# A change to a kernel

A Trainium2 kernel in raw Bass. Each change is traced through the code before it is run; then its result is given, and at the end why.

## The inputs

From the reference program:

~~~python
D_MODEL = 1024
BATCH = 1
SEQ = 1024
DEPTH = 1
CHUNK = 64
Q_BLOCK = 128
HEAD_DIM = D_MODEL // 16
N_HEADS_DIFF = D_MODEL // 256
N_HEADS_SB = D_MODEL // 128
DIFF_QK_WIDTH = N_HEADS_DIFF * 2 * HEAD_DIM
DIFF_V_WIDTH = N_HEADS_DIFF * 2 * HEAD_DIM
SB_WIDTH = N_HEADS_SB * HEAD_DIM
N_BRANCHES = 2
IN_WIDTH = 2 * DIFF_QK_WIDTH + DIFF_V_WIDTH + 3 * SB_WIDTH + N_BRANCHES * D_MODEL
D_FF = ((8 * D_MODEL // 3 + 255) // 256) * 256
CONV_WIDTH = 3
N_BUCKETS = 32
MAX_DISTANCE = 128
NORM_EPS = 1e-6
kernel_name = "hybrid_diff_stickbreak_convffn_block"
_drawn_inputs = setup_inputs
def setup_inputs(seed: int = 0) -> dict:
    key = jax.random.key(seed)
    ks = jax.random.split(key, 20)
    f32 = jnp.float32
    nrm = lambda k, shape, s: jax.random.normal(k, shape, f32) * s
    return {
        "x": nrm(ks[0], (BATCH, SEQ, D_MODEL), 1.0),
        "norm_mix_g": 1.0 + nrm(ks[1], (DEPTH, D_MODEL), 0.02),
        "w_in": nrm(ks[2], (DEPTH, D_MODEL, IN_WIDTH), D_MODEL ** -0.5),
        "diff_lambda_q1": nrm(ks[3], (DEPTH, HEAD_DIM), 0.1),
        "diff_lambda_k1": nrm(ks[4], (DEPTH, HEAD_DIM), 0.1),
        "diff_lambda_q2": nrm(ks[5], (DEPTH, HEAD_DIM), 0.1),
        "diff_lambda_k2": nrm(ks[6], (DEPTH, HEAD_DIM), 0.1),
        "diff_subln_g": 1.0 + nrm(ks[7], (DEPTH, 2 * HEAD_DIM), 0.02),
        "rel_bias": nrm(ks[8], (N_BUCKETS, N_HEADS_DIFF), 0.5),
        "w_branch_diff": nrm(ks[9], (DEPTH, DIFF_V_WIDTH, D_MODEL), DIFF_V_WIDTH ** -0.5),
        "w_branch_sb": nrm(ks[10], (DEPTH, SB_WIDTH, D_MODEL), SB_WIDTH ** -0.5),
        "w_out": nrm(ks[11], (DEPTH, D_MODEL, D_MODEL), D_MODEL ** -0.5),
        "norm_ffn_g": 1.0 + nrm(ks[12], (DEPTH, D_MODEL), 0.02),
        "w_ffn_up": nrm(ks[13], (DEPTH, D_MODEL, 2 * D_FF), D_MODEL ** -0.5),
        "ffn_conv_w": nrm(ks[14], (DEPTH, CONV_WIDTH, D_FF), CONV_WIDTH ** -0.5),
        "ffn_conv_b": nrm(ks[15], (DEPTH, D_FF), 0.02),
        "w_ffn_down": nrm(ks[16], (DEPTH, D_FF, D_MODEL), D_FF ** -0.5),
        "norm_final_g": 1.0 + nrm(ks[17], (D_MODEL,), 0.02),
    }
def setup_inputs(seed=0):
    import zlib
    import numpy as np
    out = dict(_drawn_inputs(seed))
    spreads = {}
    factors = {'norm_mix_g': 2.876,
     'diff_lambda_q1': 4.769,
     'diff_lambda_k1': 3.463,
     'diff_lambda_q2': 8.0,
     'diff_subln_g': 6.245,
     'norm_ffn_g': 4.03,
     'ffn_conv_b': 5.586,
     'norm_final_g': 2.871}
    for name, (base, spread) in spreads.items():
        noise = np.random.default_rng([zlib.crc32(name.encode()), seed]).standard_normal(out[name].shape)
        drawn = base * np.exp(spread * noise) if base else spread * noise
        out[name] = __import__('jax').numpy.asarray(drawn.astype(out[name].dtype))
    for name, factor in factors.items():
        out[name] = (out[name] * factor).astype(out[name].dtype)
    return out
~~~

## The kernel

This version passes the check below. Parts that the changes do not touch are left out, as marked.

~~~python
from contextlib import ExitStack
import numpy as np
import concourse.bass as bass
from concourse import mybir
P = 128
D = 1024
S = 1024
KT = D // P
HD = D // 16
NPAIR = 4
CHUNK = 64
QK_W = 512
# ... lines 13 to 21 left out
STRIP = 256
# ... lines 23 to 37 left out
def build(nc, t, out):
    ctx = ExitStack()
    scopes = [ctx]
    def sb(name, shape, dtype=f32):
        return scopes[-1].enter_context(nc.sbuf_tensor(name, shape, dtype))
    def sem(name):
        return ctx.enter_context(nc.semaphore(name))
    class Scope:
        def __enter__(self):
            scopes.append(ExitStack())
        def __exit__(self, *_):
            scopes.pop().close()
    with ctx:
        PS = ctx.enter_context(nc.psum_tensor("PS", [P, 8, 512], f32))
        ident = sb("ident", [P, P])
# ... lines 53 to 59 left out
        g_sub_s = sb("g_sub_s", [P, 1])
# ... lines 61 to 63 left out
        eps = sb("eps", [P, 1])
# ... lines 65 to 76 left out
        y_s = scratch("y_s", [2 * NPAIR, P, S])
        rel_s = scratch("rel_s", [NPAIR, P * TW])
        bias_s = scratch("bias_s", [NPAIR, P, TW])
        class Slots:
            def __init__(self, name):
                self.loaded = [sem(f"{name}_loaded{i}") for i in range(2)]
                self.hi = sem(f"{name}_hi")
                self.lo = sem(f"{name}_lo")
        def slot_load(w, par, src, split=None):
            if split is not None:
                nc.sync.wait_ge(w.hi, split)
                nc.sync.wait_ge(w.lo, split)
            for view, ap in src:
                nc.sync.dma_start(view, ap).then_inc(w.loaded[par], 16)
        def slot_hi(w, par, arrivals, used=None):
            nc.scalar.wait_ge(w.loaded[par], arrivals)
            if used:
                nc.scalar.wait_ge(*used)
            nc.scalar.activation(WS[:, par, 0, :], RAW[:, par, :], ACT.Copy).then_inc(w.hi, 1)
        def slot_lo(w, par, split):
            nc.gpsimd.wait_ge(w.hi, split)
            nc.gpsimd.tensor_tensor(WS[:, par, 1, :], RAW[:, par, :],
                                    WS[:, par, 0, :].bitcast(f32), ALU.subtract).then_inc(w.lo, 1)
        def raw3(par, parts=KT):
            return RAW[:, par, :].rearrange("p (k c) -> p k c", k=parts)
        def slot_view(par, parts=KT):
            return WS[:, par, :, :].rearrange("p h (k c) -> p h k c", k=parts)
# ... lines 104 to 109 left out
        def block_mm(ws, b, x, o, kts):
            for n, k in enumerate(kts):
                wk = [ws[:, i, k, b * P:(b + 1) * P] for i in range(2)]
                for half in range(2):
                    last = mm3(PS[:, o + half, :], wk,
                               [x[i][:, k, half * 512:half * 512 + 512] for i in range(2)],
                               n == 0, n == len(kts) - 1)
            return last
        class Norm:
            def __init__(self, name, gain, xn, dst, junk_bank, banks_):
                self.sq, self.rms, self.rs = sem(f"{name}_sq"), sem(f"{name}_rms"), sem(f"{name}_rs")
                self.xn_ready, self.tr = sem(f"{name}_xn"), sem(f"{name}_tr")
                self.hi, self.lo = sem(f"{name}_hi"), sem(f"{name}_lo")
                self.gain, self.xn, self.dst, self.junk, self.banks = gain, xn, dst, junk_bank, banks_
            def square(self, x, b):
                if b:
                    nc.scalar.wait_ge(self.sq, b)
                nc.scalar.activation(banks(self.junk), x, ACT.Square,
                                     accum_out=ssq[:, b:b + 1]).then_inc(self.sq, 1)
            def root(self, half):
                nc.scalar.wait_ge(self.sq, 4 * half + 4)
                nc.scalar.activation(rms[:, 4 * half:4 * half + 4], ssq[:, 4 * half:4 * half + 4],
                                     ACT.Sqrt, bias=eps[:, 0:1], scale=1.0 / D).then_inc(self.rms, 1)
            def scale(self, half, x):
# ... lines 134 to 137 left out
                for b in range(4):
                    r = 4 * half + b
                    nc.vector.tensor_scalar(self.xn(r), x(r), rstd[:, r:r + 1], None,
                                            ALU.mult).then_inc(self.xn_ready, 1)
            def transpose(self, half):
                nb = len(self.banks)
                for k in range(KT):
# ... lines 145 to 147 left out
                    if n >= nb:
                        nc.tensor.wait_ge(self.lo, n - nb + 1)
                    for b in range(4):
                        last = nc.tensor.transpose(PS[:, self.banks[n % nb], b * P:(b + 1) * P],
                                                   self.xn(4 * half + b)[:, k * P:(k + 1) * P],
                                                   ident[:, :])
                    last.then_inc(self.tr, 1)
            def split_hi(self, half):
                for k in range(KT):
                    n = half * KT + k
                    nc.scalar.wait_ge(self.tr, n + 1)
                    nc.scalar.activation(self.dst[:, 0, k, half * 512:half * 512 + 512],
                                         PS[:, self.banks[n % len(self.banks)], :], ACT.Copy,
                                         scale=self.gain[:, k:k + 1]).then_inc(self.hi, 1)
            def split_lo(self, half):
                for k in range(KT):
                    n = half * KT + k
                    nc.vector.wait_ge(self.hi, n + 1)
                    nc.vector.scalar_tensor_tensor(
                        self.dst[:, 1, k, half * 512:half * 512 + 512],
# ... lines 168 to 176 stand in the diff
                RAW = sb("RAW", [P, 2, SLOT])
                w = Slots("w_in")
                w_in = t["w_in"][0].rearrange("(k p) c -> p k c", p=P)
                s_id = sem("st_identity")
                s_const = sem("st_const")
# ... lines 182 to 190 left out
                with Scope():
                    X1 = sb("X1", [P, KT, D])
                    rel_b = sb("rel_b", [NB, NPAIR])
                    onehot = sb("onehot", [NB, TW])
                    rel_w = sb("rel_w", [NB, NPAIR, P])
                    rel_rows = sb("rel_rows", [P, NPAIR, TW])
                    bias_tile = sb("bias_tile", [P, NPAIR, TW])
# ... lines 198 to 203 left out
                    with nc.Block() as block:
                        @block.sync
                        def _(sp):
# ... lines 207 to 216 left out
                            ):
                                sp.dma_start(ap, src).then_inc(s_const, 16)
# ... lines 219 to 230 left out
                        def _(act):
# ... lines 232 to 250 left out
                            nc.scalar.activation(suffix[:, :], suffix_f[:, :], ACT.Copy).then_inc(s_ca, 1)
                            nc.scalar.activation(prefix[:, :], suffix_f[:, :], ACT.Copy,
                                                 scale=-1.0, bias=1.0).then_inc(s_ca, 1)
                            nc.scalar.activation(ident_b[:, :], ident[:, :], ACT.Copy).then_inc(s_ca, 1)
                        @block.gpsimd
                        def _(pool):
                            pool.memset(ident[:, :], 0.0).then_inc(s_id, 1)
                            pool.memset(eps[:, :], EPS).then_inc(s_id, 1)
# ... lines 259 to 273 left out
                            pool.wait_ge(s_relld, 16 * NPAIR)
# ... lines 275 to 277 left out
                        def _(dve):
                            dve.wait_ge(s_relb, 32)
                            nc.vector.tensor_copy(rel_w[:, :, :], rel_b[:, :].rearrange("b (h a) -> b h a", a=1)
                                                  .to_broadcast((NB, NPAIR, P))).then_inc(s_cd, 1)
# ... lines 282 to 299 left out
                        def _(pe):
                            pe.wait_ge(s_relb, 32)
                            pe.wait_ge(s_cd, 1)
                            for h in range(NPAIR):
                                nc.tensor.matmul(PS[:, 2 + h, 0:TW], rel_w[:, h, :], onehot[:, :], start=True,
                                                 stop=True).then_inc(s_relmm, 1)
                            pe.wait_ge(s_id, 3)
                            pe.wait_ge(s_cd, 5)
                            for half in range(2):
                                norm.transpose(half)
# ... lines 310 to 328 left out
                VD = d_stack[3].rearrange("p (b h a d) -> p b h a d", b=KT, a=2, h=2)
# ... lines 330 to 345 left out
                with nc.Block() as block:
                    @block.sync
                    def _(sp):
                        with sp.Fori(0, NQ - 1) as i:
                            for par in range(2):
                                n = i * 2 + (2 + par)
                                slot_load(w, par, [(raw3(par), w_in[:, :, bass.ds(n * STRIP, STRIP)])], n - 1)
                        sp.wait_ge(s_st[0], 16 * 3)
                        diff_loads(sp, 0)
# ... lines 355 to 377 left out
                    def _(dve):
                        with dve.Fori(0, 2) as br:
                            for q in range(NQ):
                                par = q % 2
                                if q < 4:
                                    for b in range(2):
                                        dve.wait_ge(s_hi, br * EV + (2 * q + b + 1))
                                        at = b * 2 * S
                                        nc.vector.scalar_tensor_tensor(
                                            stage[par][:, at + S:at + 2 * S], banks(b),
                                            SCALE if q < 2 else 1.0, stage[par][:, at:at + S].bitcast(f32),
                                            ALU.mult, ALU.subtract).then_inc(s_lo, 1)
                                else:
                                    for b in range(KT):
                                        dve.wait_ge(s_hi, br * EV + (8 + (q - 4) * KT + b + 1))
                                        nc.vector.tensor_tensor(v_view(par)[:, 1, b], v_out(b % 4),
                                                                v_view(par)[:, 0, b].bitcast(f32),
                                                                ALU.subtract).then_inc(s_lo, 1)
                    @block.gpsimd
                    def _(pool):
                        def strips(br, last):
                            for q in range(NQ):
                                par = q % 2
                                if not (last and q == NQ - 1):
                                    slot_lo(w, 1 - par, br * NQ + (q + 2))
                                pool.wait_ge(s_lo, br * EV + DONE[q])
                                src = stage[par].rearrange("p (b s) -> p b s", b=2).bitcast(f32)
                                if q < 4:
                                    dst = qk_s[bass.ds(br * 8 + 2 * q, 2)].rearrange("b p h s -> p b (h s)")
                                else:
                                    dst = v_s[bass.ds(br, 1), :, 2 * (q - 4):2 * (q - 4) + 2, :]\
                                        .rearrange("a p b s -> p (a b) s")
                                pool.dma_start(dst, src).then_inc(s_st[par], 16)
                        strips(0, False)
                        strips(1, True)
                        for par in range(2):
                            pool.wait_ge(s_st[par], 16 * NQ)
                    @block.tensor
                    def _(pe):
                        with pe.Fori(0, 2) as br:
                            for q in range(NQ):
                                par = q % 2
                                ws = slot_view(par)
                                pe.wait_ge(w.lo, br * NQ + (q + 1))
                                if q < 4:
                                    for b in range(2):
                                        e = 2 * q + b
                                        pe.wait_ge(s_lo, br * EV + max(e - 1, 0))
                                        block_mm(ws, b, hx, 2 * b, range(KT)).then_inc(s_mm, 1)
                                else:
                                    for b in range(KT):
                                        pe.wait_ge(s_lo, br * EV + (8 + (q - 4) * KT + b - 1))
                                        for k in range(KT):
                                            last = mm3(PS[:, b % 4, 0:STRIP],
                                                       [hx[i][:, k, b * P:(b + 1) * P] for i in range(2)],
                                                       [ws[:, i, k, :] for i in range(2)], k == 0, k == KT - 1)
                                        last.then_inc(s_mm, 1)
# ... lines 435 to 440 left out
            d_st = [sem(f"at_d_stored{i}") for i in range(2)]
# ... lines 442 to 446 left out
            b_yt, b_y, b_st = sem("at_b_y_tmp"), sem("at_b_y"), sem("at_b_stored")
# ... lines 448 to 451 left out
            MR = sb("MR", [P, 6 * S], f32r)
            WG = sb("WG", [P, 2, 2, KT, P], f32r)
# ... lines 454 to 461 left out
            AT = MR[:, 0:4 * S].rearrange("p (h j q) -> p h j q", h=2, j=KT)
# ... lines 463 to 479 left out
            GB = 7
# ... lines 481 to 513 left out
            def y_rows(blk, a, b):
                return y_s[bass.ds(blk, 1), :, a:b].rearrange("i p s -> p (i s)")
            with nc.Block() as block:
                @block.sync
                def _(sp):
# ... lines 519 to 523 left out
                    def gate_steps(i, g):
                        if g - 1 in ends_at:
                            x = ends_at[g - 1]
                            sp.wait_ge(g_ev, i * NGH + (x + 1))
                            blk = i * -NPAIR + (15 - x // 2)
                            sp.dma_start(gate_s[bass.ds(blk, 1), :, (x % 2) * 512:(x % 2) * 512 + 512]
                                         .rearrange("a p s -> p (a s)"), GS[:, x % 2, :]).then_inc(g_st[x % 2], 16)
                            if x % 2:
                                b = x // 2 + 3
                                sp.wait_ge(g_lo, i * NPAIR + b)
                                sp.dma_start(RG[:, :, :], gate_cols(b, i)).then_inc(g_ld, 16)
                    def pair(i, more):
                        for g in range(ND):
                            gate_steps(i, g)
                            if g >= 4 and g % 2 == 0:
                                o = (g - 4) // 2
                                sp.wait_ge(d_oe, i * 4 + (o + 1))
# ... lines 541 to 546 stand in the diff
                                s = tiles[step - 3][0]
                                sp.wait_ge(b_y, i * 4 + (2 * s + 2))
                                sp.dma_start(y_rows(i + NPAIR, s * 512, (s + 1) * 512), YB[:, :]).then_inc(b_st, 16)
                        if more:
                            b_loads(sp, i + 1)
                    with sp.Fori(0, NPAIR - 1) as i:
# ... lines 553 to 559 stand in the diff
                @block.tensor
                def _(pe):
                    st, mh, ml, _ = d_stack
                    sst, smh, sml, _ = b_stack
                    def gates(i, g):
                        for x, k in units_at.get(g, []):
                            b, half = divmod(x, 2)
                            if k == 0:
                                pe.wait_ge(g_ev, i * NGH + x)
                                if half == 0:
                                    pe.wait_ge(g_lo, i * NPAIR + (b + 1))
                            last = mm3(PS[:, GB, :], [WG[:, b % 2, h, k, :] for h in range(2)],
                                       [hx[h][:, k, half * 512:half * 512 + 512] for h in range(2)],
                                       k == 0, k == KT - 1)
                            if k == KT - 1:
                                last.then_inc(g_mm, 1)
                    with pe.Fori(0, NPAIR) as i:
                        pe.wait_ge(d_ld, i * 176 + 176)
                        pe.wait_ge(b_y, i * 4)
                        for step in range(ND):
                            if step < NQB:
                                for n in range(2):
                                    if step:
                                        pe.wait_ge(d_ex, i * 16 + (2 * step + n - 1))
                                    for c in range(0, width(step), 512):
# ... lines 585 to 588 left out
                                        last = nc.tensor.matmul(score_view(n, c, e), q, ml[:, n, c:e],
                                                                start=False, stop=True)
                                    last.then_inc(d_sc, 1)
                            if step >= 4 and step % 2 == 0:
# ... lines 593 to 596 left out
                                for j in range(2 * g + 2):
                                    last = mm3(PS[:, 6, 0:G2], [VD[:, j, h].rearrange("p a d -> p (a d)")
                                                                for h in range(2)],
                                               [AT[:, h, j, :] for h in range(2)], j == 0, j == 2 * g + 1)
                                last.then_inc(d_o, 1)
                            if 2 <= step < NQB + 2:
                                qb = step - 2
                                pe.wait_ge(d_a, i * NQB + (qb + 1))
                                for x, js in enumerate(fulls[qb]):
# ... lines 606 to 608 left out
                                    for j in js:
                                        last = nc.tensor.transpose(
                                            PS[:, 4 + v % 2, (j - js[0]) * P:(j - js[0] + 1) * P],
                                            PR[:, qb % 2, 0, j * P:(j + 1) * P], ident[:, :])
                                    last.then_inc(d_tr, 1)
# ... lines 614 to 616 left out
                        for step in range(B0, NT + 2):
# ... lines 618 to 625 left out
                            if 0 <= step < NT:
# ... lines 627 to 631 left out
                                for h in range(2):
                                    last = nc.tensor.matmul(PS[:, 2 + a, c:], suffix[:, :],
# ... lines 634 to 636 left out
                                last.then_inc(b_ti, 1)
                            if 0 <= step + 4 < NT:
# ... lines 639 to 646 left out
                                last = nc.tensor.matmul(z, k, sml[:, a, s * 512 + c:(s + 1) * 512],
                                                        start=False, stop=True, skip_group_check=True)
                                r = j - 4 * s
                                if r >= 0:
                                    m = c if r == 3 else r * P
                                    e = (r + 1) * P
                                    last = nc.tensor.matmul(PS[:, a, m:e], ident_b[:, :],
                                                            neg_mask[:, 2 * P - (e - m):], start=False,
                                                            stop=True, skip_group_check=True)
                                last.then_inc(b_z, 1)
                            gates(i, ND + step - B0)
                            if step >= 2:
# ... lines 659 to 663 left out
                                for h in range(2):
                                    last = nc.tensor.matmul(
# ... lines 666 to 674 left out
                def _(act):
# ... lines 676 to 746 left out
                def _(dve):
                    with dve.Fori(0, NPAIR) as i:
                        for step in range(ND):
# ... lines 750 to 760 left out
                            if 1 <= step < NQB + 1:
# ... lines 762 to 767 left out
                                nc.vector.tensor_scalar(rlam[:, qb % 2:qb % 2 + 1], rinv[:, u + 1:u + 2],
                                                        lam[:, 0:1], None, ALU.mult).then_inc(d_rl, 1)
                                dve.wait_ge(d_rl, i * NQB + (qb + 1))
                                nc.vector.tensor_scalar(p[:, 1], p[:, 1], rlam[:, qb % 2:qb % 2 + 1],
                                                        None, ALU.mult).then_inc(d_p1, 1)
                                dve.wait_ge(d_p1, i * NQB + (qb + 1))
                                nc.vector.scalar_tensor_tensor(p[:, 0], p[:, 0], rinv[:, u:u + 1], p[:, 1],
                                                               ALU.mult, ALU.subtract).then_inc(d_a, 1)
                            if 2 <= step < NQB + 2:
                                qb = step - 2
                                for x, js in enumerate(fulls[qb]):
                                    v = tr_before[qb] + x
                                    at = AT[:, :, js[0]:js[-1] + 1, (qb % 2) * P:(qb % 2 + 1) * P]
                                    dve.wait_ge(d_th, i * NTR + (v + 1))
                                    nc.vector.tensor_tensor(
                                        at[:, 1], PS[:, 4 + v % 2, 0:len(js) * P]
                                        .rearrange("p (j q) -> p j q", q=P), at[:, 0].bitcast(f32),
                                        ALU.subtract).then_inc(d_tl, 1)
                        for step in range(B0, B1):
                            if 0 <= step < NT:
# ... lines 788 to 792 left out
                                nc.vector.tensor_tensor(WF[:, step % 2, c:], ZC[:, step % 4, c:],
                                                        PS[:, 2 + a, c:], ALU.subtract).then_inc(b_ar, 1)
# ... lines 795 to 823 left out
                            if 0 <= step - 3 < NT and tiles[step - 3][1] == 0:
                                s, j, a = tiles[step - 3]
                                dve.wait_ge(b_yt, i * 4 + (2 * s + a + 1))
                                if a == 0:
                                    dve.wait_ge(b_st, i * 32 + 16 * s)
# ... lines 829 to 832 left out
                def _(pool):
                    def gate_split_lo(slot, n):
                        pool.wait_ge(g_hi, n)
                        nc.gpsimd.tensor_tensor(WG[:, slot, 1], RG[:, :, :], WG[:, slot, 0].bitcast(f32),
                                                ALU.subtract).then_inc(g_lo, 1)
                    for n in range(2):
                        gate_split_lo(n, n + 1)
                    with pool.Fori(0, NPAIR) as i:
# ... lines 841 to 844 left out
                        for step in range(B0, NT + 4):
                            if 0 <= step - 1 < NT:
                                c = first_col(*tiles[step - 1][:2])
                                pool.wait_ge(b_wh, i * NT + step)
                                nc.gpsimd.tensor_tensor(
                                    WR[:, (step - 1) % 2, 1, c:], WF[:, (step - 1) % 2, c:],
                                    WR[:, (step - 1) % 2, 0, c:].bitcast(f32), ALU.subtract).then_inc(b_wl, 1)
                            if 0 <= step + 2 < NT:
                                c = first_col(*tiles[step + 2][:2])
                                pool.wait_ge(b_sh, i * NT + (step + 3))
                                nc.gpsimd.tensor_tensor(
                                    SPR[:, (step + 2) % 4, 1, c:], SP_[:, step % 2, c:],
                                    SPR[:, (step + 2) % 4, 0, c:].bitcast(f32),
                                    ALU.subtract).then_inc(b_sl, 1)
                            g = ND + step - B0
                            if g - 1 in ends_at and ends_at[g - 1] % 2:
                                b = ends_at[g - 1] // 2
                                gate_split_lo(b % 2, i * NPAIR + (b + 3))
        with Scope():
            X = sb("X", [P, KT, D])
            YH = sb("YH", [P, 2, KT, S], f32r)
# ... lines 866 to 868 left out
            wbd = t["w_branch_diff"][0].rearrange("(k p) c -> p k c", p=P)
            wbs = t["w_branch_sb"][0].rearrange("(k p) c -> p k c", p=P)
            w_out = t["w_out"][0].rearrange("(c b p) n -> p c b n", b=2, p=P)
            def branch_src(c, par):
                cols = slice(c * STRIP, (c + 1) * STRIP)
# ... lines 874 to 953 stand in the diff
            w_up = t["w_ffn_up"][0].rearrange("(k p) (z c) -> p k z c", p=P, z=2)
            w_dn = t["w_ffn_down"][0].rearrange("(c b p) n -> p c b n", b=2, p=P)
            raw4 = [RAW[:, i, :].rearrange("p (k z c) -> p k z c", k=KT, z=2) for i in range(2)]
            xn = GT[:, :, :, :].rearrange("p i z s -> p (i z) s")
            norm = Norm("ffn", g_ffn, lambda b: xn[:, b % 4, :], YH, 0, (2, 3, 4, 5, 6, 7))
# ... lines 959 to 962 left out
            def down(ws, act_par, o, o_read, mm_sem, first=0, last_e=16):
                for e in range(first, last_e):
                    sblk, half = divmod(e, 2)
                    nc.tensor.wait_ge(o_read, o + max(e - 3, 0))
                    for b in range(2):
                        last = mm3(PS[:, 4 + e % 4, :],
                                   [MR[:, act_par, b, h, sblk * P:(sblk + 1) * P] for h in range(2)],
                                   [ws[:, h, b, half * 512:half * 512 + 512] for h in range(2)],
                                   b == 0, b == 1)
                    last.then_inc(mm_sem, 1)
            def down_add(o, mm_sem, add_sem, first=0, last_e=16):
                for e in range(first, last_e):
                    sblk, half = divmod(e, 2)
# ... lines 976 to 981 stand in the diff
                    def gate_loads(B):
                        if B >= 2:
# ... lines 984 to 991 stand in the diff
                        if n in (1, 3, 5):
                            gate_loads(n + 1)
                            gate_loads(n + 2)
                    for n in range(2):
                        sp.wait_ge(w.lo, 7 + n)
# ... lines 997 to 1002 stand in the diff
                    def hi(B):
                        act.wait_ge(m_m, B + 1)
                        nc.scalar.activation(MR[:, B // 2 % 2, B % 2, 0, :], GT[:, B % 2, 0, :],
# ... lines 1006 to 1011 stand in the diff
                            hi(0)
                            slot_hi(w, 0, 64, (m_mm, 2))
                            hi(1)
                        else:
                            hi(2 * c)
                            hi(2 * c + 1)
                            if c < 3:
                                slot_hi(w, 1, 32 * (c + 1), (m_mm, 2 * c + 2))
                                slot_hi(w, 0, 32 * (c + 2), (m_o, 16 * c))
                            else:
                                slot_hi(w, 1, 32 * 4, (m_mm, 8))
# ... lines 1023 to 1025 left out
                    for half in range(2):
                        for b in range(4 * half, 4 * half + 4):
                            act.wait_ge(m_add, 16 * 3 + 2 * b + 2)
                            norm.square(X[:, b, :], b)
                        norm.root(half)
                        if half == 0:
                            slot_hi(wf, 0, 32, (m_o, 16 * 3))
                    for half in range(2):
# ... lines 1034 to 1039 stand in the diff
                                                MR[:, B // 2 % 2, B % 2, 0, :].bitcast(f32),
                                                ALU.subtract).then_inc(m_l, 1)
                    n = 2
                    for c in range(MC):
                        if c == 0:
                            slot_lo(w, 1, n)
                            lo(0)
                            slot_lo(w, 0, n + 1)
                            lo(1)
                            n += 2
                        else:
                            lo(2 * c)
                            lo(2 * c + 1)
                            if c < 3:
                                slot_lo(w, 1, n)
                                slot_lo(w, 0, n + 1)
                                n += 2
                            else:
                                slot_lo(w, 1, n)
# ... lines 1059 to 1064 stand in the diff
                        dve.wait_ge(m_mm, B + 1)
                        g = GT[:, B % 2]
                        nc.vector.tensor_tensor(g[:, 0, :], banks(0), g[:, 0, :], ALU.mult).then_inc(m_g1, 1)
                        nc.vector.tensor_tensor(g[:, 1, :], banks(1), g[:, 1, :], ALU.mult).then_inc(m_g2, 1)
                        dve.wait_ge(m_g2, B + 1)
                        nc.vector.tensor_tensor(g[:, 0, :], g[:, 0, :], g[:, 1, :], ALU.add).then_inc(m_m, 1)
# ... lines 1071 to 1078 left out
                    dve.wait_ge(m_l, 8)
                    norm.scale(0, lambda b: X[:, b, :])
                    down_add(3 * 16, m_o, m_add, 8, 16)
                    norm.split_lo(0)
                    norm.scale(1, lambda b: X[:, b, :])
# ... lines 1084 to 1094 stand in the diff
                        pe.wait_ge(w.lo, 2 if c == 1 else 2 * c)
                        pe.wait_ge(m_g2, 2 * c)
                        branches(1, 0)
                        pe.wait_ge(w.lo, 2 * c + 1)
                        pe.wait_ge(m_l, 2 * c)
                        down(slot_view(0, 2), (c - 1) % 2, (c - 1) * 16, m_add, m_o, 0, 8)
                        pe.wait_ge(m_g2, 2 * c + 1)
                        branches(1, 1)
                        down(slot_view(0, 2), (c - 1) % 2, (c - 1) * 16, m_add, m_o, 8, 16)
                    pe.wait_ge(w.lo, 8)
                    pe.wait_ge(m_l, 8)
                    down(slot_view(1, 2), 1, 3 * 16, m_add, m_o)
# ... lines 1107 to 1114 left out
            cv = GT[:, :, :, :].rearrange("p i z s -> p (i z) s")
# ... lines 1116 to 1120 left out
            with nc.Block() as block:
# ... lines 1122 to 1125 left out
                def _(sp):
                    with sp.Fori(0, (NCH - 1) // 2) as i:
                        for x, src in enumerate((lambda p: up_src(i * 4 + 2, p), lambda p: dn_src2(i * 2, p),
                                                 lambda p: up_src(i * 4 + 3, p), lambda p: up_src(i * 4 + 4, p),
                                                 lambda p: dn_src2(i * 2 + 1, p), lambda p: up_src(i * 4 + 5, p))):
                            slot_load(w, x % 2, src(x % 2), i * 6 + (x + 1))
                    slot_load(w, 0, dn_src2(NCH - 1, 0), NSLOT - 2)
                    sp.wait_ge(w.lo, NSLOT - 1)
                    sp.dma_start(gain_row, t["norm_final_g"].rearrange("(a n) -> a n", a=1)
                                 .to_broadcast((P, D))).then_inc(o_g, 16)
                    for b in range(KT):
                        sp.wait_ge(o_y, b + 1)
                        sp.dma_start(out[0, b * P:(b + 1) * P, :], X[:, b, :]).then_inc(o_st, 16)
                    sp.wait_ge(o_st, 16 * KT)
# ... lines 1140 to 1143 left out
                def _(act):
                    def block_act(f, fi, b, par):
                        act.wait_ge(f_a, f + 1)
                        cw = bass.ds(f, 1)
                        if True:
                            nc.scalar.activation(cv[:, fi % 4, :], banks(0), ACT.Identity,
                                                 scale=conv_w[:, 2, cw], bias=conv_b[:, cw]
# ... lines 1151 to 1153 left out
                    def block_hi(f, fi, b, par):
                        act.wait_ge(f_p, f + 1)
                        nc.scalar.activation(MR[:, par, b, 0, :], cv[:, fi % 4, :], ACT.Copy).then_inc(f_h, 1)
# ... lines 1157 to 1180 left out
                    for b in range(KT):
# ... lines 1182 to 1187 left out
                        nc.scalar.activation(rms[:, b:b + 1], ssq[:, b:b + 1], ACT.Sqrt, bias=eps[:, 0:1],
                                             scale=1.0 / D).then_inc(o_rms, 1)
                @block.gpsimd
                def _(pool):
                    def block_lo(f, fi, b, par):
                        pool.wait_ge(f_h, f + 1)
                        nc.gpsimd.tensor_tensor(MR[:, par, b, 1, :], cv[:, fi % 4, :],
                                                MR[:, par, b, 0, :].bitcast(f32),
                                                ALU.subtract).then_inc(f_l, 1)
# ... lines 1197 to 1213 left out
                def _(dve):
# ... lines 1215 to 1250 left out
                def _(pe):
                    def up(f, slot, par):
                        pe.wait_ge(w.lo, slot + 1)
                        pe.wait_ge(f_c2, f)
                        block_mm(slot_view(par), 0, yx, 0, range(KT)).then_inc(f_a, 1)
                        pe.wait_ge(f_p, f)
                        block_mm(slot_view(par), 1, yx, 2, range(KT)).then_inc(f_b, 1)
                    def dn(c, slot, par, act_par):
                        pe.wait_ge(w.lo, slot + 1)
                        pe.wait_ge(f_l, c * 2 + 2)
                        down(slot_view(par, 2), act_par, c * 16, f_add, f_o)
                    up(0, 0, 0)
                    up(1, 1, 1)
                    with pe.Fori(0, (NCH - 1) // 2) as i:
                        up(i * 4 + 2, i * 6 + 2, 0)
                        dn(i * 2, i * 6 + 3, 1, 0)
                        up(i * 4 + 3, i * 6 + 4, 0)
                        up(i * 4 + 4, i * 6 + 5, 1)
                        dn(i * 2 + 1, i * 6 + 6, 0, 1)
                        up(i * 4 + 5, i * 6 + 7, 1)
                    dn(NCH - 1, NSLOT - 1, 0, 0)
# ... lines 1272 to 1293 left out
~~~

## The check

Each version is built for the chip and then run in the instruction-level simulator with its race detector on. The run must end, and the outputs must be finite and agree with the reference within bounds. A version can fail by a data race, a semaphore race, a deadlock, NaN or inf, wrong values, a read of memory that it has not written, or a refusal by the build. The simulator fills memory that was never written with NaN and refuses most reads of bytes that still belong to an earlier tile.

## Change 1, to the kernel above

~~~diff
--- before.py
+++ after.py
@@ -168,9 +168,11 @@
                         PS[:, self.banks[n % len(self.banks)], :], self.gain[:, k:k + 1],
                         self.dst[:, 0, k, half * 512:half * 512 + 512].bitcast(f32),
                         ALU.mult, ALU.subtract).then_inc(self.lo, 1)
+        DS = sb("DS", [P, 8 * S], f32r)
+        Y = DS[:, :].bitcast(f32).rearrange("p (k s) -> p k s", k=KT)
+        y_early, y_last = sem("sl_y_early"), sem("sl_y_last")
         with Scope():
             HT = sb("HT", [P, 2, KT, S], f32r)
-            DS = sb("DS", [P, 8 * S], f32r)
             BT = sb("BT", [P, TW])
             with Scope():
                 WS = sb("WS", [P, 2, 2, SLOT], f32r)
@@ -541,6 +543,12 @@
                                 sp.dma_start(y_rows(i, o * G2, (o + 1) * G2), YD[:, o % 2, :]).then_inc(d_st[o % 2], 16)
                         if more:
                             diff_loads(sp, i + 1)
+                        else:
+                            for par in range(2):
+                                sp.wait_ge(d_st[par], 16 * 2 * NPAIR)
+                            sp.wait_ge(b_st, 16 * 2 * (NPAIR - 1))
+                            for k in range(KT - 1):
+                                sp.dma_start(Y[:, k, :], y_s[k]).then_inc(y_early, 16)
                         for step in range(B0, B1):
                             gate_steps(i, ND + step - B0)
                             if 0 <= step - 3 < NT and tiles[step - 3][1:] == (0, 1):
@@ -553,7 +561,6 @@
                         pair(i, True)
                     pair(NPAIR - 1, False)
                     for par in range(2):
-                        sp.wait_ge(d_st[par], 16 * 2 * NPAIR)
                         sp.wait_ge(g_st[par], 16 * 4 * NPAIR)
                     sp.wait_ge(b_st, 16 * 2 * NPAIR)
                     sp.wait_ge(g_ld, 16 * (4 * NPAIR + 3))
@@ -874,80 +881,25 @@
                 return [(raw3(par)[:, 0:4, :], wbd[:, :, cols]), (raw3(par)[:, 4:8, :], wbs[:, :, cols])]
             def out_src(c, par):
                 return [(raw3(par, 2)[:, b:b + 1, :], w_out[:, c, b:b + 1, :]) for b in range(2)]
-            m_y = [sem(f"sl_y{k}") for k in range(KT)]
-            m_sq, m_ss, m_rt = sem("sl_square"), sem("sl_sum"), sem("sl_sqrt")
-            m_rc, m_yn = sem("sl_recip"), sem("sl_normed")
-            m_on = sem("sl_ones")
+            m_on, m_sq, m_ss = sem("sl_ones"), sem("sl_square"), sem("sl_sum")
+            m_rt, m_rc, m_dg = sem("sl_sqrt"), sem("sl_recip"), sem("sl_diagonal")
+            m_bc, m_yn = sem("sl_broadcast"), sem("sl_normed")
             m_yh, m_yp, m_yv = sem("sl_y_hi"), sem("sl_y_lo_pool"), sem("sl_y_lo_dve")
             m_x = sem("mg_x")
+            GT = sb("GT", [P, 2, 2, S])
             ORDER = (4, 5, 6, 7, 0, 1, 2, 3)
-            with Scope():
-                Y = sb("Y", [P, KT, S])
-                SQ = sb("SQ", [P, 8, 512])
-                ones = sb("ones", [P, P])
-                units = [(h, c) for h in range(NPAIR) for c in range(2)]
-                with nc.Block() as block:
-                    @block.sync
-                    def _(sp):
-                        for k in (0, 4, 1, 5, 2, 6, 3, 7):
-                            sp.dma_start(Y[:, k, :], y_s[k]).then_inc(m_y[k], 16)
-                        slot_load(w, 0, branch_src(0, 0))
-                        slot_load(w, 1, branch_src(1, 1))
-                        for b in range(KT):
-                            sp.dma_start(X[:, b, :], t["x"][0, b * P:(b + 1) * P, :]).then_inc(m_x, 16)
-                    @block.scalar
-                    def _(act):
-                        for h in range(NPAIR):
-                            act.wait_ge(m_y[h], 16)
-                            nc.scalar.activation(SQ[:, 2 * h:2 * h + 2, :].rearrange("p a s -> p (a s)"), Y[:, h, :],
-                                                 ACT.Square).then_inc(m_sq, 1)
-                        for n in range(8):
-                            act.wait_ge(m_ss, n + 1)
-                            nc.scalar.activation(SQ[:, n, :], PS[:, n, :], ACT.Sqrt, bias=eps[:, 0:1],
-                                                 scale=1.0 / P).then_inc(m_rt, 1)
-                        for k in ORDER:
-                            if k < 4:
-                                act.wait_ge(m_yn, 2 * k + 2)
-                            else:
-                                act.wait_ge(m_y[k], 16)
-                            nc.scalar.activation(YH[:, 0, k, :], Y[:, k, :], ACT.Copy).then_inc(m_yh, 1)
-                        slot_hi(w, 0, 32)
-                    @block.tensor
-                    def _(pe):
-                        pe.wait_ge(m_on, 1)
-                        for n in range(8):
-                            pe.wait_ge(m_sq, n // 2 + 1)
-                            nc.tensor.matmul(PS[:, n, :], ones[:, :], SQ[:, n, :], start=True,
-                                             stop=True).then_inc(m_ss, 1)
-                    def lo(eng, n, done):
-                        k = ORDER[n]
-                        eng.wait_ge(m_yh, n + 1)
-                        eng.tensor_tensor(YH[:, 1, k, :], Y[:, k, :], YH[:, 0, k, :].bitcast(f32),
-                                          ALU.subtract).then_inc(done, 1)
-                    @block.vector
-                    def _(dve):
-                        for n, (h, c) in enumerate(units):
-                            dve.wait_ge(m_rt, n + 1)
-                            nc.vector.reciprocal(SQ[:, n, :], SQ[:, n, :]).then_inc(m_rc, 1)
-                            dve.wait_ge(m_rc, n + 1)
-                            y = Y[:, h, c * 512:(c + 1) * 512]
-                            nc.vector.scalar_tensor_tensor(y, y, g_sub_s[:, 0:1], SQ[:, n, :], ALU.mult,
-                                                           ALU.mult).then_inc(m_yn, 1)
-                        for n in (1, 3, 4, 5, 6, 7):
-                            lo(nc.vector, n, m_yv)
-                    @block.gpsimd
-                    def _(pool):
-                        pool.memset(ones[:, :], 1.0).then_inc(m_on, 1)
-                        for n in (0, 2):
-                            lo(nc.gpsimd, n, m_yp)
-                        slot_lo(w, 0, 1)
+            ones = sb("ones", [P, P])
+            root = sb("root", [P, NPAIR * KT])
+            scale = sb("scale", [P, NPAIR * KT])
+            SQ = X[:, 0:4, :]
+            DG = X[:, 4:6, :].rearrange("p r (c q) -> p r c q", c=KT)
+            YN = SQ
             m_gl = [sem(f"mg_gates{i}") for i in range(2)]
             m_sg = sem("mg_sigmoid")
             m_mm, m_g1, m_g2, m_m = sem("mg_mm"), sem("mg_gated_d"), sem("mg_gated_b"), sem("mg_merged")
             m_h, m_l = sem("mg_hi"), sem("mg_lo")
             m_o, m_add = sem("mg_out"), sem("mg_added")
-            MR = sb("MR_b", [P, 2, 2, 2, S], f32r)
-            GT = sb("GT", [P, 2, 2, S])
+            MR = DS[:, :].rearrange("p (i b h s) -> p i b h s", i=2, b=2, h=2)
             gate_v = gate_s.rearrange("(z b) p s -> p b z s", z=2)
             yx = [YH[:, 0], YH[:, 1]]
             wf = Slots("w_ff")
@@ -976,6 +928,12 @@
                     nc.vector.wait_ge(mm_sem, o + (e + 1))
                     xs = X[:, sblk, half * 512:half * 512 + 512]
                     nc.vector.tensor_tensor(xs, PS[:, 4 + e % 4, :], xs, ALU.add).then_inc(add_sem, 1)
+            def y_lo(eng, n, done):
+                k = ORDER[n]
+                eng.wait_ge(m_yh, n + 1)
+                src = YN[:, k, :] if k < 4 else Y[:, k, :]
+                eng.tensor_tensor(YH[:, 1, k, :], src, YH[:, 0, k, :].bitcast(f32),
+                                  ALU.subtract).then_inc(done, 1)
             with nc.Block() as block:
                 @block.sync
                 def _(sp):
@@ -984,8 +942,18 @@
                             sp.wait_ge(m_h, B - 1)
                             sp.wait_ge(m_l, B - 1)
                         sp.dma_start(GT[:, B % 2, :, :], gate_v[:, B]).then_inc(m_gl[B % 2], 16)
+                    sp.dma_start(Y[:, 7, :], y_s[7]).then_inc(y_last, 16)
+                    slot_load(w, 0, branch_src(0, 0))
                     gate_loads(0)
                     gate_loads(1)
+                    slot_load(w, 1, branch_src(1, 1))
+                    def x_load(b):
+                        sp.dma_start(X[:, b, :], t["x"][0, b * P:(b + 1) * P, :]).then_inc(m_x, 16)
+                    for b in (6, 7):
+                        x_load(b)
+                    sp.wait_ge(m_yv, 6)
+                    for b in range(6):
+                        x_load(b)
                     slots = [(out_src, 0), (branch_src, 2), (out_src, 1), (branch_src, 3), (out_src, 2), (out_src, 3)]
                     for n, (src, c) in enumerate(slots):
                         slot_load(w, n % 2, src(c, n % 2), n + 1)
@@ -997,6 +965,33 @@
                         slot_load(wf, n, up_src(n, n))
                 @block.scalar
                 def _(act):
+                    def square(h):
+                        if h == 0:
+                            act.wait_ge(y_early, 16 * (KT - 1))
+                        nc.scalar.activation(SQ[:, h, :], Y[:, h, :], ACT.Square).then_inc(m_sq, 1)
+                    def sqrt(h):
+                        act.wait_ge(m_ss, h + 1)
+                        nc.scalar.activation(root[:, h * KT:(h + 1) * KT], PS[:, (0, 1, 6, 7)[h], 0:KT],
+                                             ACT.Sqrt, bias=eps[:, 0:1], scale=1.0 / P).then_inc(m_rt, 1)
+                    def y_hi(n):
+                        k = ORDER[n]
+                        if k < 4:
+                            act.wait_ge(m_yn, 2 * k + 2)
+                        elif k == 7:
+                            act.wait_ge(y_last, 16)
+                        src = YN[:, k, :] if k < 4 else Y[:, k, :]
+                        nc.scalar.activation(YH[:, 0, k, :], src, ACT.Copy).then_inc(m_yh, 1)
+                    for h in range(NPAIR):
+                        square(h)
+                    sqrt(0)
+                    y_hi(0)
+                    sqrt(1)
+                    y_hi(1)
+                    sqrt(2)
+                    slot_hi(w, 0, 32)
+                    sqrt(3)
+                    for n in range(2, KT):
+                        y_hi(n)
                     def sig(B):
                         act.wait_ge(m_gl[B % 2], 16 * (B // 2 + 1))
                         nc.scalar.activation(GT[:, B % 2, :, :], GT[:, B % 2, :, :], ACT.Sigmoid).then_inc(m_sg, 1)
@@ -1006,6 +1001,8 @@
                                              ACT.Copy).then_inc(m_h, 1)
                     sig(0)
                     sig(1)
+                    act.wait_ge(m_yv, 6)
+                    act.wait_ge(m_yp, 2)
                     for c in range(MC):
                         if c == 0:
                             slot_hi(w, 1, 32)
@@ -1034,6 +1031,10 @@
                         norm.split_hi(half)
                 @block.gpsimd
                 def _(pool):
+                    pool.memset(ones[:, :], 1.0).then_inc(m_on, 1)
+                    for n in range(2):
+                        y_lo(nc.gpsimd, n, m_yp)
+                    slot_lo(w, 0, 1)
                     def lo(B):
                         pool.wait_ge(m_h, B + 1)
                         nc.gpsimd.tensor_tensor(MR[:, B // 2 % 2, B % 2, 1, :], GT[:, B % 2, 0, :],
@@ -1059,6 +1060,34 @@
                     slot_lo(wf, 0, 1)
                 @block.vector
                 def _(dve):
+                    def diagonals(h):
+                        at = slice(h * KT, (h + 1) * KT)
+                        dve.wait_ge(m_rt, h + 1)
+                        nc.vector.reciprocal(scale[:, at], root[:, at]).then_inc(m_rc, 1)
+                        dve.wait_ge(m_rc, h + 1)
+                        if h >= 2:
+                            dve.wait_ge(m_bc, h - 1)
+                        for c in range(KT):
+                            n = h * KT + c
+                            nc.vector.tensor_scalar(DG[:, h % 2, c, :], ident[:, :], scale[:, n:n + 1],
+                                                    None, ALU.mult).then_inc(m_dg, 1)
+                    def normed(h):
+                        dve.wait_ge(m_bc, h + 1)
+                        for c in range(2):
+                            at = slice(c * 512, (c + 1) * 512)
+                            nc.vector.scalar_tensor_tensor(
+                                YN[:, h, at], Y[:, h, at], g_sub_s[:, 0:1],
+                                PS[:, 2 + 2 * (h % 2) + c, :], ALU.mult, ALU.mult).then_inc(m_yn, 1)
+                    diagonals(0)
+                    for h in range(NPAIR):
+                        if h < 3:
+                            diagonals(h + 1)
+                        if h == 2:
+                            y_lo(nc.vector, 2, m_yv)
+                            y_lo(nc.vector, 3, m_yv)
+                        normed(h)
+                    for n in range(4, KT):
+                        y_lo(nc.vector, n, m_yv)
                     dve.wait_ge(m_x, 16 * KT)
                     def gate(B):
                         dve.wait_ge(m_sg, B + 1)
@@ -1084,11 +1113,39 @@
                     norm.split_lo(1)
                 @block.tensor
                 def _(pe):
-                    def branches(par, b):
-                        block_mm(slot_view(par), b, yx, 0, range(4))
-                        block_mm(slot_view(par), b, yx, 2, range(4, 8)).then_inc(m_mm, 1)
+                    def sums(h):
+                        pe.wait_ge(m_sq, h + 1)
+                        for c in range(KT):
+                            last = nc.tensor.matmul(PS[:, (0, 1, 6, 7)[h], c:c + 1], SQ[:, h, c * P:(c + 1) * P],
+                                                    ones[:, 0:1], start=True, stop=True)
+                        last.then_inc(m_ss, 1)
+                    def broadcast(h):
+                        pe.wait_ge(m_dg, KT * (h + 1))
+                        if h >= 2:
+                            pe.wait_ge(m_yn, 2 * h - 2)
+                        for c in range(KT):
+                            last = nc.tensor.matmul(
+                                PS[:, 2 + 2 * (h % 2) + c // 4, c % 4 * P:(c % 4 + 1) * P],
+                                ones[:, :], DG[:, h % 2, c, :], start=True, stop=True)
+                        last.then_inc(m_bc, 1)
+                    pe.wait_ge(m_on, 1)
+                    sums(0)
+                    sums(1)
+                    sums(2)
+                    broadcast(0)
+                    sums(3)
+                    for h in range(1, NPAIR):
+                        broadcast(h)
+                    def branches(par, b, first=False):
+                        block_mm(slot_view(par), b, yx, 2, range(4, 8))
+                        if first:
+                            pe.wait_ge(m_yv, 6)
+                        block_mm(slot_view(par), b, yx, 0, range(4)).then_inc(m_mm, 1)
                     pe.wait_ge(w.lo, 1)
-                    branches(0, 0)
+                    pe.wait_ge(m_yp, 2)
+                    pe.wait_ge(m_yv, 2)
+                    pe.wait_ge(m_yn, 6)
+                    branches(0, 0, True)
                     pe.wait_ge(m_g2, 1)
                     branches(0, 1)
                     for c in range(1, MC):
~~~

### Trace

1. The diff, hunk by hunk.
 - `DS` (8·S f32r, 32 KiB per partition) moves out of the `HT` scope to the enclosing one. `Y` is its f32 view, eight rows of S. New semaphores are `y_early` and `y_last`.
 - Attention `sp`: the last pair waits `d_st` and `b_st`, then loads `y_s[0..6]` into `Y`. The closing `d_st` waits go.
 - The separate sub-norm block goes, with `Y`, `SQ`, `ones`, `m_y`. `GT` is allocated earlier. `root`, `scale`, `ones` are new. `SQ`/`YN` are `X[:, 0:4]`, `DG` is `X[:, 4:6]`, `MR` is a view of `DS`.
 - `y_lo` is added. `sp` loads row 7, slots, gates and X 6, 7, then X 0..5 after `m_yv` 6.
 - ACT, Pool, DVE and PE each gain a prologue. Banks 0, 1, 6, 7 take sums; 2..5 take broadcasts. `branches` swaps its two halves.

2. Are the early loads into `DS` safe against attention readers? `d_stack` appears on PE as `st, mh, ml` and `VD`. Before the `else` branch, the g loop has run `sp.wait_ge(d_oe, i * 4 + (o + 1))`, with the last o = 3 if ND covers step 10. That is set only after the pair's last `d_o`, and the score matmuls precede it in PE order. The Trainium skill (TensorE) states that matmuls start and complete in program order, so every earlier read is finished. The passing code issues `diff_loads(sp, i + 1)` here, so `d_stack` is already overwritten during the b steps. The definitions of `d_stack` and `diff_loads` are left out; the sizes fit (VD's b·a·h·d is 8·2·2·64 = 2S, and four such make 8S).

3. Are the DRAM rows complete? Each `d_st[par]` gets two stores per pair, four pairs, 8·16 = 128 = `16 * 2 * NPAIR`, which is the full total. Rows 0..3 are landed. `b_st` gets two stores per pair, so `16 * 2 * (NPAIR - 1)` = 96 is all stores of pairs 0..2, rows 4..6. At that point no pair 3 b store has been issued by this queue, so no later increment can fill the count. `range(KT - 1)` reads rows 0..6 exactly. Row 7 is read after the block's final `sp.wait_ge(b_st, 16 * 2 * NPAIR)`. All waited stores were issued earlier by the same `sp`, so no deadlock forms.

4. Who waits for `Y`? ACT does `act.wait_ge(y_early, 16 * (KT - 1))` = 112 = 7·16, the whole total. DVE first reads `Y` in `normed(0)`, after `m_bc` 1, which follows `m_dg`, `m_rt`, and so ACT. Row 7 is n = 3 in `ORDER`; `y_hi(3)` waits `y_last` 16, and `y_lo` 3 waits `m_yh` 4. Pool reads rows 4, 5 after `m_yh` 1 and 2. Every reader is ordered.

5. Is the arithmetic the same? `sums(h)`: lhsT is SQ[:, h, 128 columns], rhs is ones[:, 0:1], so out[q, c] is the sum over partitions for token c·128+q. `sqrt` takes columns 0:8 with scale 1/P and eps, as the old code did. The reciprocal gives `scale`; `DG` = ident times that column, a diagonal. `broadcast` gives out[m, q] = the sum over k of ones·DG, which is scale[q] on every partition. Chunk c goes to bank 2+2(h%2)+c//4, columns (c%4)·128, matching `normed`'s two 512-wide reads. Operands are all f32. `normed` has one PSUM tensor input, which is legal.

6. Do several `start=True` matmuls in a bank destroy earlier columns? By the Trainium skill (PSUM), `first_mm` clears bits and not data, and none of these groups accumulates over several matmuls. The eight sums columns and four broadcast chunks keep their data.

7. PSUM banks between engines. PE writes sums to 0, 1, 6 then broadcast(0) to 2, 3, then sums(3) to 7. ACT reads each sums bank after `m_ss` h+1, and PE has moved to another bank. broadcast(2) reuses 2, 3 after `m_yn` 2, which is both halves of normed(0); broadcast(3) reuses 4, 5 after `m_yn` 4. `branches(0, 0, True)` first writes banks 2, 3 after `m_yn` 6, i.e. normed(2) finished, while normed(3) reads 4, 5. Its second half writes 0, 1 after `m_yv` 6, when all sqrt reads are long done. `down` writes 4..7 later still. No bank is shared at once.

8. Does the swapped order in `branches` break the gate? `m_mm` now rides on the last matmul into banks 0, 1; PE completes in order, so banks 2, 3 are complete as well. Contents are unchanged: k 0..3 in `banks(0)`, 4..7 in `banks(1)`. The first half needs YH 4..7: `m_yp` 2 gives 4, 5 and `m_yv` 2 gives 6, 7, their hi parts implied by `m_yh`. The second half needs `m_yv` 6, which is YH 0..3.

9. `X` reuse. `normed(h)` overwrites SQ[h], which PE read in sums(h): the chain `m_ss` → `m_rt` → DVE's wait in `diagonals(h)` orders it. DG is two-deep; `dve.wait_ge(m_bc, h - 1)` for h = 2 is 1, broadcast(0) done; for h = 3 it is 2. `y_lo` reads of YN follow `m_yh`, which followed `m_yn`, so the same-engine read after write has a semaphore. X rows 6, 7 are loaded early and overlap neither view. Rows 0..5 wait `m_yv` 6: all y_lo done, hence `m_yh` 8, `m_bc` 4. DVE waits `m_x` 128 before using X as the residual.

10. `MR` over `Y`. `hi(0)` writes DS[0:S], which is Y row 0; `hi(2)` writes row 4. ACT waits `m_yv` 6 and `m_yp` 2 before the c loop, covering DVE and Pool readers; ACT's own y_hi reads are covered by `m_yh` inside those. Pool's `lo(B)` follows `m_h`. The later phase uses `MR` with the same shape and `DS` is still allocated.

11. Deadlock, by trips. DVE: diag 0 (`m_rt` 1), diag 1 (`m_rt` 2), normed 0 (`m_bc` 1), diag 2 (`m_rt` 3), normed 1, diag 3 (`m_rt` 4), y_lo 2, 3, normed 2, 3, y_lo 4..7. ACT: sqrt 0, y_hi 0, sqrt 1, y_hi 1, sqrt 2, slot_hi, sqrt 3, y_hi 2.. ; sqrt 3 needs sums(3), after broadcast(0), after diag 0. `y_hi(4)` needs `m_yn` 2, from normed 0, which needs only earlier items. `slot_hi(w, 0, 32)` has its two DMAs issued before `sp` blocks on `m_yv`. Pool does `m_on`, y_lo 0, 1, then slot_lo after `w.hi` 1. PE waits `w.lo` 1, satisfied. No cycle appears.

12. Slot counts: `loaded[0]` 32 then 64, `loaded[1]` 32, Pool's n starting at 2: the order of `w.hi`/`w.lo` is unchanged. Semaphores shrink: eight `m_y` go, four new names come.

13. Space. Attention holds the same 32 KiB. In the later scope `DS` replaces `MR_b` byte for byte; `ones` adds 512 bytes, `root` and `scale` 128 each, so 768 bytes. Lines 866-868 and 1107-1120 are left out, so no total can be formed; a refusal there is a residual risk. The old scratch `Y` and `SQ` are gone.

14. Weighing. The riskiest new access is the early DMA into `DS` during the last pair's b steps, closed by the final `d_oe` wait plus the `d_st` and `b_st` totals. Next is `MR` over `Y`, closed by `act.wait_ge(m_yv, 6)` and `act.wait_ge(m_yp, 2)`. No fault was found in the printed lines; the forecast is a pass.

Verdict before the run: it passes the check (chance of passing: 87 in 100).

### Result

The version passed the check.

## Why change 1 passed

A near version failed with a data race:

~~~text
PsumBankConflict: PSUM bank conflict (core 0): PE WRITE(PS) and the earlier DVE READ(PS) both use PSUM bank 2, partitions 0-31, and nothing orders them: the earlier instruction is DVE instruction #926 and engine PE is only synchronized with DVE instructions through #925.
[cut]
~~~

From that version to this one:

~~~diff
--- before.py
+++ after.py
@@ -1145,4 +1145,5 @@
                     pe.wait_ge(m_yp, 2)
                     pe.wait_ge(m_yv, 2)
+                    pe.wait_ge(m_yn, 6)
                     branches(0, 0, True)
                     pe.wait_ge(m_g2, 1)
~~~

The tightest place is bank 2/3 reuse at the first branch matmul. `normed(2)` reads `PS[:, 2 + 2 * (h % 2) + c, :]`, banks 2 and 3, and `branches(0, 0, True)` now begins with `block_mm(slot_view(par), b, yx, 2, range(4, 8))`, which writes the same two banks.

On DVE, at h = 2, the order is `diagonals(3)`, `y_lo` 2, `y_lo` 3, then `normed(2)`. So `pe.wait_ge(m_yv, 2)` is met by `y_lo` 3, just before those reads, and `w.lo` 1 and `m_yp` 2 concern Pool. `pe.wait_ge(m_yn, 6)` closes the gap: `normed` increments twice per head, so 6 means both reads of heads 0, 1 and 2 are complete. `normed(3)` reads banks 4 and 5.

The near version lacks only that line. Its message has PE synchronized through DVE #925, likely `y_lo` 3, and in conflict with #926, likely the bank 2 read of `normed(2)`; it names the tensor, the bank, the partitions, the engines, the kinds of access and the instruction numbers, but no line of the code.

The rule comes from the message and from the Trainium skill (PSUM): two engines need an ordering when they touch one bank × quadrant. The skill says a TensorE write beside a VectorE read raises `PSUM_COLLISION`; the near version on a chip was not run.

The trace in hindsight. The forecast was right. Step 7 decided it: it names `m_yn` 6 as the guard of banks 2 and 3 while `normed(3)` reads 4 and 5, which is the line whose absence failed.

Step 9 is false where it says of `m_yv` 6, "all y_lo done". `m_yv` counts only DVE's six; Pool's two count in `m_yp`. No harm follows, since Pool's two read `Y` rows 4 and 5, not `X`.

Step 2 rested on left-out `d_stack`, `diff_loads` and the `d_oe` increment, and step 13 on left-out allocations, though line 1115, inside a range it calls left out, is printed and allocates nothing. The pass settles the build's space doubt and finds no race in the early loads in the simulator; nothing on a chip was run.

To carry over. When a change moves a PSUM bank's first writer ahead of other work, check that its wait counts the last read of that bank, not a semaphore the reader's engine raises just before that read.
